# Final softmax total and overflow check of the last four-batch group moved to accumulating TensorE matmuls in PSUM

A Trainium2 kernel in Tile, reviewed for correctness before it was run.

## The reference

~~~python
import numpy as np
def setup_inputs():
    B, N, D = 8, 4096, 512
    return {
        "x": np.random.randn(B, N, D).astype(np.float32),
        "y": np.random.randn(B, N, D).astype(np.float32),
    }
def reference(x, y):
    gram = np.matmul(x, y.transpose(0, 2, 1))
    diag = np.diagonal(gram, axis1=1, axis2=2)
    diag = diag - diag.max(axis=-1, keepdims=True)
    exp = np.exp(diag)
    return (exp / exp.sum(axis=-1, keepdims=True)).astype(np.float32)
import numpy as _np_drawn
_drawn = setup_inputs
def setup_inputs():
    _np_drawn.random.seed(257031952)
    return _drawn()
~~~

## The kernel before

This version passed the check below.

~~~python
from contextlib import ExitStack
import concourse.bass as bass
import concourse.tile as tile
from concourse import bass_utils, mybir
from concourse import bass_isa
from concourse._compat import with_exitstack
@with_exitstack
def kernel_body(
    ctx: ExitStack,
    tc: tile.TileContext,
    x: bass.AP,
    y: bass.AP,
    out: bass.AP,
):
    nc = tc.nc
    ctx.enter_context(tc.manual_schedule())
    f32 = mybir.dt.float32
    Alu = mybir.AluOpType
    Act = mybir.ActivationFunctionType
    X = mybir.AxisListType.X
    B, N, D = x.shape
    P = nc.NUM_PARTITIONS
    G = 32
    Q = P // G
    C = N // G
    R = 32
    K = 6
    W = 2
    F = 17
    V = 8
    L = 320
    TOP = 1e30
    S = B // Q * (C // R)
    xv = x.rearrange("(s b) (j c) d -> s (b j) c d", b=Q, j=G)
    yv = y.rearrange("(s b) (j c) d -> s (b j) c d", b=Q, j=G)
    ov = out.rearrange("(s b) (j c) -> s (b j) c", b=Q, j=G)
    big = ctx.enter_context(tc.tile_pool(name="big", bufs=1))
    small = ctx.enter_context(tc.tile_pool(name="small", bufs=1))
    xs = [big.tile([P, R * D + i], f32, name=f"xs{i}") for i in range(2)]
    ys = big.tile([P, R * D + 1], f32, name="ys")
    side = big.tile([P, K * D], f32, name="side")
    psum = ctx.enter_context(tc.tile_pool(name="psum", bufs=1, space=bass.MemoryType.PSUM))
    diag = [small.tile([P, C + i], f32, name=f"diag{i}") for i in range(B // Q)]
    res = [small.tile([P, C], f32, name=f"res{i}") for i in range(B // Q)]
    exp0 = small.tile([P, C], f32, name="exp0")
    parts = small.tile([P, 5], f32, name="parts")
    ones = small.tile([P, 1], f32, name="ones")
    nc.gpsimd.memset(ones, 1.0)
    def columns(t, r0, n):
        c0 = t % (C // R) * R + r0
        return slice(c0, c0 + n)
    def rows(tile_, r0, n):
        return tile_[:, r0 * D : (r0 + n) * D].rearrange("p (r d) -> p r d", d=D)
    def dots_of(t, r0, n):
        return diag[t * R // C][:, columns(t, r0, n)]
    def load(tile_, view, t, r0, n):
        nc.sync.dma_start(out=rows(tile_, r0, n), in_=view[t * R // C, :, columns(t, r0, n), :])
    def load_x(t, r0, n):
        load(xs[t % 2], xv, t, r0, n)
    def load_y(t, r0, n):
        load(ys, yv, t, r0, n)
    def products(t, r0, n, yt):
        xt = rows(xs[t % 2], r0, n)
        nc.vector.tensor_tensor(out=xt, in0=xt, in1=yt, op=Alu.mult)
    def sums(t, r0, n):
        nc.vector.tensor_reduce(out=dots_of(t, r0, n), in_=rows(xs[t % 2], r0, n), axis=X, op=Alu.add)
    def sums_act(t, r0, n):
        for r in range(r0, r0 + n):
            row = xs[t % 2][:, r * D : (r + 1) * D]
            nc.scalar.activation(out=row, in_=row, func=Act.Copy, accum_out=dots_of(t, r, 1))
    def dot(t, e0, n, got):
        xt = xs[t % 2][:, e0 : e0 + n]
        nc.vector.scalar_tensor_tensor(
            out=xt, in0=xt, scalar=1.0, in1=ys[:, e0 : e0 + n], op0=Alu.mult, op1=Alu.mult, accum_out=got
        )
    def over_quadrant(name, column, op, negate=False):
        got = small.tile([P, 1], f32, name=name)
        nc.vector.tensor_reduce(
            out=got, in_=column.to_broadcast([P, G]), axis=X, op=op, negate=negate, apply_transpose=True
        )
        return got
    def largest(out, d):
        nc.vector.tensor_reduce(out=out, in_=d, axis=X, op=Alu.max)
    def exps(i, d):
        mxp = small.tile([P, 1], f32, name=f"mxp{i}")
        largest(mxp, d)
        nmx = over_quadrant(f"nmx{i}", mxp, Alu.max, negate=True)
        sump = small.tile([P, 1], f32, name=f"sump{i}")
        nc.scalar.activation(out=res[i], in_=diag[i][:, :C], func=Act.Exp, bias=nmx, scale=1.0, accum_out=sump)
        return sump
    def normalize(i, sump):
        total = over_quadrant(f"sum{i}", sump, Alu.add)
        rc = small.tile([P, 1], f32, name=f"rc{i}")
        nc.vector.reciprocal(out=rc, in_=total)
        nc.vector.tensor_single_scalar(out=res[i], in_=res[i], scalar=rc, op=Alu.mult)
    nc.vector.addr_align(128, offset=0, max_nops=0)
    nc.scalar.addr_align(128, offset=0, max_nops=0)
    for _ in range(5):
        nc.sync.drain()
    for t in range(S - 2):
        if t == 0:
            load_x(t, 0, 2)
        load_x(t, 2 if t == 0 else 0, R - 2 if t == 0 else R)
        load_y(t, 0, R)
        nc.scalar.activation(out=side, in_=ys[:, (R - K) * D : R * D], func=Act.Copy)
        if t == C // R:
            normalize(0, sump)
        products(t, 0, R - K, rows(ys, 0, R - K))
        products(t, R - K, K, rows(side, 0, K))
        sums(t, 0, R - W)
        sums_act(t, R - W, W)
        if t == C // R - 1:
            sump = exps(0, diag[0])
    t = S - 2
    load_x(t, 0, R)
    for r0, n in ((0, F), (F, R - F)):
        load_y(t, r0, n)
        products(t, r0, n, rows(ys, r0, n))
    sums(t, R - V, V)
    sums_act(t, 0, R - V)
    t += 1
    H = C - R
    largest(diag[1][:, C:], diag[1][:, :H])
    nm0 = over_quadrant("nm0", diag[1][:, C:], Alu.max, negate=True)
    nc.vector.memset(ys[:, R * D : R * D + 1], 1.0)
    def exps_ahead(c0, c1, part):
        nc.scalar.activation(
            out=exp0[:, c0:c1], in_=diag[1][:, c0:c1], func=Act.Exp, bias=nm0, scale=1.0, accum_out=part
        )
    exps_ahead(0, H, parts[:, 0:1])
    x1, y1, done = 0, 0, 0
    for i, (n, m) in enumerate(((15, F), (8, 8), (5, 4), (2, 2))):
        for tile_, view, r0, k in ((xs[t % 2], xv, x1, n), (ys, yv, y1, m)):
            load(tile_, view, t, r0, k)
            if tile_ is ys:
                y1 += m
            else:
                x1 += n
            while done < min(x1, y1):
                dot(t, done * D, D, dots_of(t, done, 1))
                done += 1
        if i < 3:
            exps_ahead(H + x1 - n, H + x1, parts[:, i + 1 : i + 2])
    E = R * D
    cut = E - L
    tail = xv[t * R // C].rearrange("p c d -> p (c d)")
    o = columns(t, 0, R).start * D
    nc.sync.dma_start(out=xs[t % 2][:, x1 * D : cut], in_=tail[:, o + x1 * D : o + cut])
    load_y(t, y1, R - y1)
    nc.sync.dma_start(out=xs[t % 2][:, cut:E], in_=tail[:, o + cut : o + E])
    for p, n in ((0, G), (G, G), (2 * G, G), (3 * G, G)):
        nc.sync.dma_start(out=ov[0, p : p + n, :], in_=res[0][p : p + n, :])
    dot(t, (R - 2) * D, D, dots_of(t, R - 2, 1))
    exps_ahead(C - 4, C - 1, parts[:, 4:5])
    others = small.tile([P, 1], f32, name="others")
    nc.scalar.activation(out=parts, in_=parts, func=Act.Copy, accum_out=others)
    dot(t, (R - 1) * D, D - L, xs[t % 2][:, E:])
    dot(t, cut, L + 1, dots_of(t, R - 1, 1))
    exps_ahead(C - 1, C, None)
    mxp = small.tile([P, 1], f32, name="mxp")
    largest(mxp, diag[1][:, H:])
    sump = small.tile([P, 1], f32, name="sump")
    nc.vector.tensor_tensor(out=sump, in0=exp0[:, C - 1 :], in1=others, op=Alu.add)
    total = over_quadrant("total", sump, Alu.add)
    rc = small.tile([P, 1], f32, name="rc")
    nc.vector.reciprocal(out=rc, in_=total)
    nc.vector.tensor_single_scalar(out=res[1], in_=exp0, scalar=rc, op=Alu.mult)
    nc.scalar.dma_start(out=ov[1], in_=res[1])
    all_ = psum.tile([1, 1], f32, name="all_")
    nc.tensor.matmul(all_, lhsT=sump, rhs=ones, start=True, stop=True)
    fits = small.tile([1, 1], mybir.dt.int32, name="fits")
    nc.vector.tensor_single_scalar(out=fits, in_=all_, scalar=TOP, op=Alu.is_lt)
    nmx = over_quadrant("nmx", mxp, Alu.max, negate=True)
    sumx = small.tile([P, 1], f32, name="sumx")
    resx = small.tile([P, C], f32, name="resx")
    nc.scalar.activation(out=resx, in_=diag[1][:, :C], func=Act.Exp, bias=nmx, scale=1.0, accum_out=sumx)
    totalx = over_quadrant("totalx", sumx, Alu.add)
    rcx = small.tile([P, 1], f32, name="rcx")
    nc.vector.reciprocal(out=rcx, in_=totalx)
    nc.vector.tensor_single_scalar(out=resx, in_=resx, scalar=rcx, op=Alu.mult)
    fit = nc.values_load(fits, engines=(mybir.EngineType.SP,), min_val=0, max_val=1)
    with tc.If(fit == 0):
        nc.sync.dma_start(out=ov[1], in_=resx)
_INS = ['x', 'y']
_OUTS = [((8, 4096), 'float32')]
def kernel(**inputs):
    import numpy as _np
    import concourse.bacc as _bacc
    import concourse.tile as _tile
    from concourse import mybir as _mybir
    from concourse.bass_utils import run_bass_kernel_spmd as _run
    nc = _bacc.Bacc("TRN2", target_bir_lowering=False, num_devices=1)
    arrays, args = {}, []
    for name in _INS:
        a = _np.ascontiguousarray(inputs[name])
        if a.dtype.kind in "iu":
            a = a.astype(_np.int64)
        arrays[f"in_{name}_dram"] = a
        args.append(nc.dram_tensor(f"in_{name}_dram", a.shape, _mybir.dt.from_np(a.dtype), kind="ExternalInput").ap())
    for i, (shape, dtype) in enumerate(_OUTS):
        dt = _mybir.dt.from_np(_np.dtype(dtype))
        args.append(nc.dram_tensor(f"out_{i}_dram", shape, dt, kind="ExternalOutput").ap())
    with _tile.TileContext(nc) as tc:
        kernel_body(tc, *args)
    r = _run(nc, [arrays], core_ids=[0])
    got = tuple(r.results[0][f"out_{i}_dram"] for i in range(len(_OUTS)))
    return got[0]
~~~

## The change

The change shortens the tail after the last dot product. A block-diagonal matrix of ones, `quads`, lets TensorE sum the per-partition exponentials over each 32-partition batch. The part already known (`others`) is multiplied ahead of time, and only the last column, `exp0[:, C - 1 :]`, is accumulated at the end. A second accumulation into `all_` replaces the old matmul over `sump` for the overflow test, and that test moves to GpSimd.

~~~diff
--- before.py
+++ after.py
@@ -45,8 +45,14 @@
     exp0 = small.tile([P, C], f32, name="exp0")
     parts = small.tile([P, 5], f32, name="parts")
     ones = small.tile([P, 1], f32, name="ones")
     nc.gpsimd.memset(ones, 1.0)
+    quads = small.tile([P, P], f32, name="quads")
+    nc.gpsimd.memset(quads, 0.0)
+    for q in range(Q):
+        nc.gpsimd.memset(quads[q * G : (q + 1) * G, q * G : (q + 1) * G], 1.0)
+    total = psum.tile([P, 1], f32, name="total")
+    all_ = psum.tile([1, 1], f32, name="all_")
     def columns(t, r0, n):
         c0 = t % (C // R) * R + r0
         return slice(c0, c0 + n)
     def rows(tile_, r0, n):
@@ -153,24 +159,23 @@
     dot(t, (R - 2) * D, D, dots_of(t, R - 2, 1))
     exps_ahead(C - 4, C - 1, parts[:, 4:5])
     others = small.tile([P, 1], f32, name="others")
     nc.scalar.activation(out=parts, in_=parts, func=Act.Copy, accum_out=others)
+    nc.tensor.matmul(total, lhsT=quads, rhs=others, start=True, stop=False)
+    nc.tensor.matmul(all_, lhsT=others, rhs=ones, start=True, stop=False)
     dot(t, (R - 1) * D, D - L, xs[t % 2][:, E:])
     dot(t, cut, L + 1, dots_of(t, R - 1, 1))
     exps_ahead(C - 1, C, None)
     mxp = small.tile([P, 1], f32, name="mxp")
     largest(mxp, diag[1][:, H:])
-    sump = small.tile([P, 1], f32, name="sump")
-    nc.vector.tensor_tensor(out=sump, in0=exp0[:, C - 1 :], in1=others, op=Alu.add)
-    total = over_quadrant("total", sump, Alu.add)
+    nc.tensor.matmul(total, lhsT=quads, rhs=exp0[:, C - 1 :], start=False, stop=True)
+    nc.tensor.matmul(all_, lhsT=exp0[:, C - 1 :], rhs=ones, start=False, stop=True)
     rc = small.tile([P, 1], f32, name="rc")
     nc.vector.reciprocal(out=rc, in_=total)
     nc.vector.tensor_single_scalar(out=res[1], in_=exp0, scalar=rc, op=Alu.mult)
     nc.scalar.dma_start(out=ov[1], in_=res[1])
-    all_ = psum.tile([1, 1], f32, name="all_")
-    nc.tensor.matmul(all_, lhsT=sump, rhs=ones, start=True, stop=True)
     fits = small.tile([1, 1], mybir.dt.int32, name="fits")
-    nc.vector.tensor_single_scalar(out=fits, in_=all_, scalar=TOP, op=Alu.is_lt)
+    nc.gpsimd.tensor_single_scalar(out=fits, in_=all_, scalar=TOP, op=Alu.is_lt)
     nmx = over_quadrant("nmx", mxp, Alu.max, negate=True)
     sumx = small.tile([P, 1], f32, name="sumx")
     resx = small.tile([P, C], f32, name="resx")
     nc.scalar.activation(out=resx, in_=diag[1][:, :C], func=Act.Exp, bias=nmx, scale=1.0, accum_out=sumx)
~~~

## The check

The check is the build for the chip, then a run in the instruction-level simulator with its race detector on. The run must end, and the outputs must be finite and agree with the reference within bounds. The ways it can end:

A. it passes
B. a data race: two accesses to the same memory (SBUF, PSUM or DRAM) that nothing orders, a PSUM bank conflict among them
C. a semaphore race: a wait that different increments can meet, or an increment or clear that is not ordered with a wait and can change what the wait sees
D. deadlock or hang: instructions wait on each other for ever, whether the build finds the cycle, the simulator stops, or the run times out
E. NaN or inf turns up in an output or on the way
F. wrong values: finite, but they differ from the reference by more than the check allows
G. a read of memory that was never written or still holds another tile's data, or an access out of bounds
H. the build refuses the kernel: no space, an operand or instruction that the hardware rules do not allow, or a check of the builder such as low-precision accumulation
I. the chip stops the program with an error

## The review, before the run

**Engine access to PSUM (highest risk).** `all_` is allocated by `psum.tile([1, 1], f32, name="all_")` from the pool opened with `space=bass.MemoryType.PSUM`. The comparison that consumes it was `nc.vector.tensor_single_scalar(...)` and is now `nc.gpsimd.tensor_single_scalar(out=fits, in_=all_, scalar=TOP, op=Alu.is_lt)`.

The engine is named explicitly, so Tile has no choice of engine to make. Nothing copies `all_` to SBUF first, so the operand is the PSUM tile itself. The Trainium skill's page "PSUM — Partial Sum Buffer" states that GpSimd has no read or write path to PSUM and that the back end's verifier rejects any GpSimd instruction with a PSUM operand. The line is straight-line code, outside the `tc.If`, so the instruction is always emitted. No input data or branch avoids it.

**PSUM allocation and accumulation groups.** `total` and `all_` have distinct tags with `bufs=1`, and each is padded to one bank, so two of eight banks are used. Their groups interleave on PE as `total` start, `all_` start, `total` stop, `all_` stop. Because the banks differ, the second `start=True` cannot clear the first group's written-bits. Each group has one start and one accumulating matmul. Safe.

**Matmul shapes.**
- `lhsT=quads` is [128,128] and `rhs=others` is [128,1], giving [128,1].
- `lhsT=others` with `rhs=ones` gives [1,1].
- The second pair uses `exp0[:, C - 1 :]`, which is [128,1].
- All operands are f32 and start at partition 0. Safe.

**`quads`.** GpSimd zeroes the whole tile, then writes four 32×32 blocks of ones at partitions 0, 32, 64 and 96 (`Q = 4`, `G = 32`). The overlap is a write-after-write that Tile tracks, so it is harmless. TensorE's read is a tracked dependency. The matrix is symmetric, so the transpose inside matmul changes nothing. Every element is written. Space is 512 bytes per partition. Adding up the tiles:
- `xs` and `ys` are about 64 KiB each, 192 KiB in all.
- `side` is 12 KiB.
- The small [P,128] tiles, now including `quads`, come to about 3.5 KiB, plus some padded columns.

The total is close to the roughly 208 KiB usable. The removed `sump` and SBUF `total` columns give a little back. This is a secondary way for the build to refuse.

**Ordering of the operands.** `others` is written by ScalarE's `accum_out` before both first matmuls. Column `C - 1` of `exp0` is written by `exps_ahead(C - 1, C, None)` before both second matmuls. `nc.vector.reciprocal(out=rc, in_=total)` follows the stop matmul and is a legal VectorE read of f32 PSUM. Tile supplies the semaphores, and no manual increments or waits exist to miscount. Program order shows no cycle between engines.

**Bank collisions.** VectorE reads `total` after the last write to that bank. PE's remaining write is to the bank of `all_`. Safe.

**Numerics.** The five parts cover columns 0–95, 96–110, 111–118, 119–123 and 124–126, and column 127 is added by the second matmul. That is all 128 columns once. The sum equals the old `others + exp0[:, C-1]` reduced over each quadrant. Diagonal values have a standard deviation near 23, and the shift is the maximum of 3072 of 4096 values per batch, so no exponential comes near `TOP`. An infinity would turn into NaN through the zeros of `quads`, but this data does not reach that.

**Fallback path.** `fits` stays an SBUF int32 tile read by `values_load`. The branch and the `resx` store are unchanged.

**Least trusted place.** It is the GpSimd comparison on `all_`. The arithmetic and ordering around it hold up, but the operand is illegal for the engine, and that is decided before any simulation.

Chances: A 3%, B 1%, C 1%, D 1%, E 1%, F 1%, G 1%, H 90%, I 1%.

Forecast: H.

## The result

The version was refused by the build.

~~~text
ValueError: I-254 (InstTensorScalarPtr): ins[0], tensor 'all__85', is in PSUM, which the Pool engine (nc.gpsimd) cannot read or write, and the compiler refuses it. Issue this instruction on nc.vector or nc.scalar, or give it a tensor in SBUF
  line 209, in kernel: kernel_body(tc, *args)
  line 177, in kernel_body: nc.gpsimd.tensor_single_scalar(out=fits, in_=all_, scalar=TOP, op=Alu.is_lt)
~~~

## The repair

A later version passed the same check. Against the failing version:

~~~diff
--- before.py
+++ after.py
@@ -42,16 +42,20 @@
     psum = ctx.enter_context(tc.tile_pool(name="psum", bufs=1, space=bass.MemoryType.PSUM))
     diag = [small.tile([P, C + i], f32, name=f"diag{i}") for i in range(B // Q)]
     res = [small.tile([P, C], f32, name=f"res{i}") for i in range(B // Q)]
-    exp0 = small.tile([P, C], f32, name="exp0")
+    def column(name):
+        return small.tile([P, 1], f32, name=name)
     parts = small.tile([P, 5], f32, name="parts")
-    ones = small.tile([P, 1], f32, name="ones")
+    others = column("others")
+    ones = column("ones")
     nc.gpsimd.memset(ones, 1.0)
+    every = psum.tile([1, 1], f32, name="every")
+    whole = small.tile([1, 1], f32, name="whole")
+    fits = small.tile([1, 1], mybir.dt.int32, name="fits")
     quads = small.tile([P, P], f32, name="quads")
     nc.gpsimd.memset(quads, 0.0)
     for q in range(Q):
         nc.gpsimd.memset(quads[q * G : (q + 1) * G, q * G : (q + 1) * G], 1.0)
     total = psum.tile([P, 1], f32, name="total")
-    all_ = psum.tile([1, 1], f32, name="all_")
     def columns(t, r0, n):
         c0 = t % (C // R) * R + r0
         return slice(c0, c0 + n)
@@ -131,7 +135,7 @@
     nc.vector.memset(ys[:, R * D : R * D + 1], 1.0)
     def exps_ahead(c0, c1, part):
         nc.scalar.activation(
-            out=exp0[:, c0:c1], in_=diag[1][:, c0:c1], func=Act.Exp, bias=nm0, scale=1.0, accum_out=part
+            out=res[1][:, c0:c1], in_=diag[1][:, c0:c1], func=Act.Exp, bias=nm0, scale=1.0, accum_out=part
         )
     exps_ahead(0, H, parts[:, 0:1])
     x1, y1, done = 0, 0, 0
@@ -158,29 +162,28 @@
         nc.sync.dma_start(out=ov[0, p : p + n, :], in_=res[0][p : p + n, :])
     dot(t, (R - 2) * D, D, dots_of(t, R - 2, 1))
     exps_ahead(C - 4, C - 1, parts[:, 4:5])
-    others = small.tile([P, 1], f32, name="others")
     nc.scalar.activation(out=parts, in_=parts, func=Act.Copy, accum_out=others)
     nc.tensor.matmul(total, lhsT=quads, rhs=others, start=True, stop=False)
-    nc.tensor.matmul(all_, lhsT=others, rhs=ones, start=True, stop=False)
+    nc.tensor.matmul(every, lhsT=others, rhs=ones, start=True, stop=False)
     dot(t, (R - 1) * D, D - L, xs[t % 2][:, E:])
     dot(t, cut, L + 1, dots_of(t, R - 1, 1))
     exps_ahead(C - 1, C, None)
-    mxp = small.tile([P, 1], f32, name="mxp")
+    mxp = column("mxp1")
     largest(mxp, diag[1][:, H:])
-    nc.tensor.matmul(total, lhsT=quads, rhs=exp0[:, C - 1 :], start=False, stop=True)
-    nc.tensor.matmul(all_, lhsT=exp0[:, C - 1 :], rhs=ones, start=False, stop=True)
-    rc = small.tile([P, 1], f32, name="rc")
+    nc.tensor.matmul(total, lhsT=quads, rhs=res[1][:, C - 1 :], start=False, stop=True)
+    nc.tensor.matmul(every, lhsT=res[1][:, C - 1 :], rhs=ones, start=False, stop=True)
+    rc = column("rc1")
     nc.vector.reciprocal(out=rc, in_=total)
-    nc.vector.tensor_single_scalar(out=res[1], in_=exp0, scalar=rc, op=Alu.mult)
+    nc.vector.tensor_single_scalar(out=res[1], in_=res[1], scalar=rc, op=Alu.mult)
+    nc.scalar.activation(out=whole, in_=every, func=Act.Copy)
+    nc.gpsimd.tensor_single_scalar(out=fits, in_=whole, scalar=TOP, op=Alu.is_lt)
     nc.scalar.dma_start(out=ov[1], in_=res[1])
-    fits = small.tile([1, 1], mybir.dt.int32, name="fits")
-    nc.gpsimd.tensor_single_scalar(out=fits, in_=all_, scalar=TOP, op=Alu.is_lt)
-    nmx = over_quadrant("nmx", mxp, Alu.max, negate=True)
-    sumx = small.tile([P, 1], f32, name="sumx")
+    nmx = over_quadrant("nmx1", mxp, Alu.max, negate=True)
+    sumx = column("sumx")
     resx = small.tile([P, C], f32, name="resx")
     nc.scalar.activation(out=resx, in_=diag[1][:, :C], func=Act.Exp, bias=nmx, scale=1.0, accum_out=sumx)
     totalx = over_quadrant("totalx", sumx, Alu.add)
-    rcx = small.tile([P, 1], f32, name="rcx")
+    rcx = column("rcx")
     nc.vector.reciprocal(out=rcx, in_=totalx)
     nc.vector.tensor_single_scalar(out=resx, in_=resx, scalar=rcx, op=Alu.mult)
     fit = nc.values_load(fits, engines=(mybir.EngineType.SP,), min_val=0, max_val=1)
~~~

## Which parts matter

Each of these was run through the same check:

- only the part of the repair at lines 134 to 134 (from `out=exp0[:, c0:c1], in_=diag[1][:, c0:c1], func=Act.Exp, bias=nm0, sca`) of the failing version: was refused by the build, as before
- only the part of the repair at lines 183 to 183 (from `rcx = small.tile([P, 1], f32, name="rcx")`) of the failing version: was refused by the build, as before
- the repair without its part at lines 54 to 54 (from `all_ = psum.tile([1, 1], f32, name="all_")`) of the failing version: passed the check
- the repair without its part at lines 183 to 183 (from `rcx = small.tile([P, 1], f32, name="rcx")`) of the failing version: passed the check

## Why

**The fault.** `all_` comes from the pool opened with `space=bass.MemoryType.PSUM`, in the line `all_ = psum.tile([1, 1], f32, name="all_")`. Its only reader became `nc.gpsimd.tensor_single_scalar(out=fits, in_=all_, scalar=TOP, op=Alu.is_lt)`. The engine is named in the call, so nothing can route the comparison elsewhere. The operand is the PSUM tile itself, with no copy to SBUF in between.

The builder checks the operands of this instruction, an `InstTensorScalarPtr`. It finds that `ins[0]`, tensor `all__85`, is in PSUM and raises `ValueError`. The traceback ends at line 177, which is that call. No data value, semaphore or trip count takes part, and the `tc.If` further down does not guard the line. The version before the change had the same comparison on the same kind of tile, issued on `nc.vector`, and it passed.

**What removes it.** Two lines of the repair act together: `nc.scalar.activation(out=whole, in_=every, func=Act.Copy)` and `nc.gpsimd.tensor_single_scalar(out=fits, in_=whole, scalar=TOP, op=Alu.is_lt)`. ScalarE may read PSUM, and `whole` is a [1, 1] tile from `small`, so GpSimd now reads SBUF. The allocation of `whole` belongs with them. This cures the fault, because the forbidden access no longer exists. The comparison and its threshold are unchanged.

**What does not.**
- Writing the exponentials to `res[1]` in `exps_ahead` was run alone and refused as before.
- Using `column("rcx")` was run alone and refused as before. The repair without it passed.
- The repair that keeps the `all_` allocation beside `every` also passed, so dropping that tile is not needed.
- The rename to `every`, the `column` helper, the new tile names and the earlier allocation of `fits` and `others` change no engine and no memory space in the refused instruction.

**What is not settled.** No run has the two `whole` lines by themselves. The builder stopped at the first illegal operand, so the refused version was never shown to fit in SBUF. Its four tiles in `big`, its seven tiles of 128 or 129 columns, including `resx` and `quads`, the five columns of `parts` and fifteen single-column tiles come to 212,572 bytes per partition unpadded. If each tile is padded to 32 bytes, they come to 213,088. The Trainium skill's page "SBUF — State Buffer" gives about 208 KiB usable. Removing `exp0` frees 512 bytes, so it may matter for space even though it does nothing for the reported error.

The smallest change the message supports is to put the comparison back on `nc.vector` with `all_` as input. That is not run together with `quads` and the accumulating matmuls, and it would leave the space question open.

## On a chip

The access itself is impossible on the chip: the Trainium skill's page "PSUM — Partial Sum Buffer" says GpSimd cannot touch PSUM and that the compiler back end's verifier refuses such an instruction. The kernel would therefore not be built for the chip, and nothing shown says what hardware would do if it were forced through.

## The review in hindsight

The review was right in both letter and line. The deciding step was to follow `all_` from its new reader back to its allocation: "Nothing copies `all_` to SBUF first, so the operand is the PSUM tile itself." It also noted that the engine is explicit and that the line lies outside the `tc.If`.

There is a real flaw in the space count. The review listed the tiles, called the total "close to the roughly 208 KiB usable" and stopped there. Finishing the sum gives 212,572 bytes unpadded, which is roughly 250 under the usable size of about 212,800. With 32-byte padding it gives 213,088, which is roughly 250 over. Whether space was a second reason for refusal depends on the padding and on the exact usable size, and the review left that undecided. This does not affect the forecast, since both outcomes are refusals by the build.

## What to carry to other kernels

When an instruction moves from one engine to another, trace every operand back to the pool that allocated it. GpSimd cannot read or write PSUM, so a matmul result must first be copied to SBUF by ScalarE or VectorE, or be consumed on one of those two engines. A build error also hides what comes after it: when the same change adds SBUF tiles, finish the byte count with padding instead of stopping at "close".
